# A change to a kernel

A Trainium2 kernel in raw Bass. Each change is traced through the code before it is run; then its result is given, and at the end why.

## The inputs

From the reference program:

~~~python
D_MODEL = 1024
BATCH = 1
SEQ = 512
DEPTH = 2
N_MIXERS = 2
N_RET_LAYERS = (DEPTH + 1) // 2
N_CONV_LAYERS = DEPTH // 2
RET_HEADS = 4
RET_DK = 256
RET_DV = 512
RET_QK = RET_HEADS * RET_DK
RET_V = RET_HEADS * RET_DV
RET_IN = 2 * RET_QK + 2 * RET_V
RET_CHUNK = 128
ROPE_BASE = 10000.0
CONV_WIDTH = 31
MOE_GROUPS = 4
MOE_EXPERTS_PER_GROUP = 8
MOE_EXPERTS = MOE_GROUPS * MOE_EXPERTS_PER_GROUP
MOE_TOPK = 2
MOE_FF = 512
MOE_BLOCK = 128
NORM_EPS = 1e-6
kernel_name = "hybrid_retention_conformer_hmoe"
_drawn_inputs = setup_inputs
def setup_inputs(seed: int = 0) -> dict:
    key = jax.random.key(seed)
    ks = iter(jax.random.split(key, 32))
    D = D_MODEL
    f32 = jnp.float32
    def nrm(shape, scale):
        return jax.random.normal(next(ks), shape, f32) * scale
    x = jax.random.normal(next(ks), (BATCH, SEQ, D), f32)
    offs = jax.random.randint(next(ks), (BATCH, 1), 0, 1024, dtype=jnp.int32)
    positions = (jnp.arange(SEQ, dtype=jnp.int32)[None, :] + offs).astype(jnp.int32)
    return {
        "x": x,
        "positions": positions,
        "norm_mix_g": 1.0 + nrm((DEPTH, D), 0.01),
        "norm_ffn_g": 1.0 + nrm((DEPTH, D), 0.01),
        "ret_w_in": nrm((N_RET_LAYERS, D, RET_IN), D ** -0.5),
        "ret_head_g": 1.0 + nrm((N_RET_LAYERS, RET_V), 0.01),
        "ret_w_out": nrm((N_RET_LAYERS, RET_V, D), RET_V ** -0.5),
        "conv_w_pw1": nrm((N_CONV_LAYERS, D, 2 * D), D ** -0.5),
        "conv_b_pw1": nrm((N_CONV_LAYERS, 2 * D), 0.01),
        "conv_w_dw": nrm((N_CONV_LAYERS, CONV_WIDTH, D), CONV_WIDTH ** -0.5),
        "conv_b_dw": nrm((N_CONV_LAYERS, D), 0.01),
        "conv_ln_g": 1.0 + nrm((N_CONV_LAYERS, D), 0.01),
        "conv_ln_b": nrm((N_CONV_LAYERS, D), 0.01),
        "conv_w_pw2": nrm((N_CONV_LAYERS, D, D), D ** -0.5),
        "conv_b_pw2": nrm((N_CONV_LAYERS, D), 0.01),
        "moe_w_rg": nrm((DEPTH, D, MOE_GROUPS), D ** -0.5),
        "moe_b_rg": nrm((DEPTH, MOE_GROUPS), 0.01),
        "moe_w_re": nrm((DEPTH, D, MOE_EXPERTS), D ** -0.5),
        "moe_b_re": nrm((DEPTH, MOE_EXPERTS), 0.01),
        "moe_w_gate": nrm((DEPTH, MOE_EXPERTS, D, MOE_FF), D ** -0.5),
        "moe_w_up": nrm((DEPTH, MOE_EXPERTS, D, MOE_FF), D ** -0.5),
        "moe_w_down": nrm((DEPTH, MOE_EXPERTS, MOE_FF, D), MOE_FF ** -0.5),
        "final_norm_g": 1.0 + nrm((D,), 0.01),
    }
def setup_inputs(seed=0):
    import zlib
    import numpy as np
    out = dict(_drawn_inputs(seed))
    spreads = {}
    factors = {'ret_head_g': 12.794,
     'conv_b_pw1': 3.908,
     'conv_b_dw': 3.539,
     'conv_ln_g': 33.315,
     'conv_ln_b': 32.31,
     'conv_b_pw2': 21.432,
     'moe_b_rg': 15.118,
     'final_norm_g': 32.057,
     'norm_ffn_g': 5.572,
     'moe_b_re': 4.593}
    for name, (base, spread) in spreads.items():
        noise = np.random.default_rng([zlib.crc32(name.encode()), seed]).standard_normal(out[name].shape)
        drawn = base * np.exp(spread * noise) if base else spread * noise
        out[name] = jnp.asarray(drawn.astype(out[name].dtype))
    for name, factor in factors.items():
        out[name] = (out[name] * factor).astype(out[name].dtype)
    return out
~~~

## The kernel

This version passes the check below. Parts that the changes do not touch are left out, as marked.

~~~python
from contextlib import ExitStack
import numpy as np
import concourse.bass as bass
from concourse import mybir
ALU = mybir.AluOpType
ACT = mybir.ActivationFunctionType
F32 = mybir.dt.float32
F32R = mybir.dt.float32r
I32 = mybir.dt.int32
U32 = mybir.dt.uint32
AX = mybir.AxisListType.X
P = 128
S = 512
D = 1024
NT = S // P
KT = D // P
HEADS, DK, DV = 4, 256, 512
QK, RV = HEADS * DK, HEADS * DV
WIDTH = 31
# ... lines 20 to 25 left out
BLK = 32
QW = D // 4
GRP = 8
NBLK = 72
# ... lines 30 to 33 left out
NWT = 4
TILES = 8
C_ID, C_TRI, C_ONE, C_IOTA, C_MOD = 0, 128, 256, 384, 456
C_INV, C_QOFF, C_REV4, C_REV32, C_A = 584, 585, 586, 590, 622
C_EYE, C_HALVES, NCONST = 630, 662, 698
G_MIX, G_FFN, G_HEAD, B_PW1, B_DW, LN_G, LN_B, W_DW = 0, 16, 32, 48, 64, 72, 80, 88
G_ROWS = W_DW + KT * WIDTH
NPAR = G_ROWS + NL * KT
# ... lines 42 to 44 left out
HELD = (15, 13)
# ... lines 46 to 52 left out
        self.eng, self.sem, self.n = eng, sem, 0
# ... lines 54 to 61 left out
def program(nc, x_in, pos_in, const_in, decay_in, par_in, w_qk, w_v, w_g, w_out, w_pw1, w_pw2, b_pw2,
            w_router, b_router, w_gu0, w_gu1, w_down, g_final, tok_in, out):
    with ExitStack() as ctx:
        def sb(name, shape, dt=F32):
            return ctx.enter_context(nc.sbuf_tensor(name, shape, dt))
        def sem(name):
            return ctx.enter_context(nc.semaphore(name))
# ... lines 69 to 72 left out
        ps = ctx.enter_context(nc.psum_tensor("ps", [P, 8, 512], F32))
# ... lines 74 to 78 left out
        area_a_at = next_tensor()
        area_a = sb("area_a", [P, 4096])
        area_b_at = next_tensor()
        area_b = sb("area_b", [P, KT * (S + PAD)])
        area_c_at = next_tensor()
        area_c = sb("area_c", [P, 6144])
        trig_at = next_tensor()
        trig = sb("trig", [P, 2, S])
        const = sb("const", [P, NCONST])
        par = sb("par", [P, NPAR])
        wr = sb("wr", [P, NL, KT, NG + NE])
        bias_2 = sb("bias_2", [P, D])
# ... lines 91 to 112 left out
        oT_hi = over("oT_hi", [P, NT, S], area_a_at, 2048)
        oT_lo = over("oT_lo", [P, NT, S], area_c_at, 2048)
# ... lines 115 to 121 left out
        ident = const[:, C_ID:C_ID + P]
        ones = const[:, C_ONE:C_ONE + P]
        eps = small[:, 0:1]
        ss = small[:, 4:8]
        rt = small[:, 8:12]
        rstd = small[:, 12:16]
        group_exp = small[:, 48:64]
        expert_exp = small[:, 16:20]
        ss_first, ss_bias = small[:, 41:45], small[:, 20:24]
# ... lines 131 to 137 stand in the diff
        sg = area_b[:, 2048:4096].rearrange("p (j s) -> p j s", j=NT)
        uT = area_b[:, :].rearrange("p (c s) -> p c s", c=KT)
        qT = area_c[:, 0:1024].rearrange("p (d s) -> p d s", d=2)
        kT = area_c[:, 1024:2048].rearrange("p (d s) -> p d s", d=2)
        tmp = area_c[:, 2048:4096].rearrange("p (d s) -> p d s", d=4)
        ang, turns, low, wrap = (tmp[:, n, :] for n in range(4))
        sin, cos = trig[:, 0, :], trig[:, 1, :]
        decay = area_c[:, 4096:6144].rearrange("p (h s) -> p h s", h=HEADS)
        z = area_c[:, 0:4096].rearrange("p (c s) -> p c s", c=KT)
# ... lines 147 to 167 left out
        gfin = bias_2[:, :]
# ... lines 169 to 171 left out
        const_loaded = sem("const_loaded")
        first_loaded = sem("first_loaded")
        decay_loaded = sem("decay_loaded")
        par_loaded = sem("par_loaded")
        router_loaded = sem("router_loaded")
        pos_loaded = sem("pos_loaded")
        gfin_loaded = sem("gfin_loaded")
        out_stored = sem("out_stored")
        dve_link = sem("dve_link")
        act_link = sem("act_link")
        root_ready = sem("root_ready")
        x_root_ready, x_scale_ready = sem("x_root_ready"), sem("x_scale_ready")
        xn_ready = sem("xn_ready")
        hT_mm = sem("hT_mm")
        hT_even = sem("hT_even")
        hT_odd = sem("hT_odd")
        hi_ready, lo_ready, tile_used = sem("hi_ready"), sem("lo_ready"), sem("tile_used")
        hThi_ready, hTlo_ready, oTlo_ready = sem("hThi_ready"), sem("hTlo_ready"), sem("oTlo_ready")
# ... lines 190 to 212 stand in the diff
            both(n) for n in ("slots_hot", "slots_spread", "tok_loaded", "slot_known", "tok_hot", "y_split", "y_rounded", "first_mm", "second_mm", "added"))
        gu_half = both("gu_half")
        hgT_ready, gu_mm, silu_ready, act_ready, aT_ready, y_mm = (
            both(n) for n in ("hgT_ready", "gu_mm", "silu_ready", "act_ready", "aT_ready", "y_mm"))
# ... lines 217 to 221 left out
        in_conv = [32, 32, 16, 16, 0, 0, 0, 0, 0]
        ret_tiles = HEADS * 4 * TILES
        pw1_tiles = 4 * TILES
        def diagonal(c, n):
# ... lines 226 to 232 stand in the diff
            def load_slot(s, w):
                sp.dma_start(places[s], w).then_inc(slot_loaded[s], 16)
            qk_all, v_all, g_all, o_all = (w.rearrange("h p c -> (h p) c") for w in (w_qk, w_v, w_g, w_out))
            sp.dma_start(const[:, :], const_in).then_inc(const_loaded, 16)
            for i in range(NT):
                sp.dma_start(x[:, i, :], x_in[i * P:(i + 1) * P, :]).then_inc(x_loaded[i], 16)
            sp.dma_start(ring[:, 0, 0:1024], w_qk[0, :, 0:1024]).then_inc(first_loaded, 16)
            sp.dma_start(ring[:, 0, 1024:SLOT], w_qk[0, :, 1024:SLOT]).then_inc(slot_loaded[0], 16)
            sp.dma_start(area_b[:, 0:S].bitcast(I32), pos_in.partition_broadcast(P)).then_inc(pos_loaded, 16)
            load_slot(1, w_v[0])
# ... lines 243 to 249 stand in the diff
            with sp.Fori(1, HEADS) as h:
                sp.wait_ge(lo_ready, 4 * TILES * h - 3 * TILES)
                load_slot(0, qk_all[bass.ds(h * P, P), :])
                sp.wait_ge(lo_ready, 4 * TILES * h - 2 * TILES)
                load_slot(1, v_all[bass.ds(h * P, P), :])
                sp.wait_ge(lo_ready, 4 * TILES * h - TILES)
                load_slot(2, g_all[bass.ds(h * P, P), :])
                sp.wait_ge(lo_ready, 4 * TILES * h)
                load_slot(3, o_all[bass.ds(h * P, P), :])
            def first_experts(l, tiles):
                sources = [(w_gu0, 0), (w_gu1, 0), (w_down, 0), (w_gu0, 1), (w_gu1, 1), (w_down, 1)]
                for s, (w, e) in enumerate(sources):
                    if s < 4:
                        sp.wait_ge(lo_ready, tiles[s])
                    elif s == 4:
                        sp.wait_ge(tile_used, NWT + tiles[4])
                    load_slot(s, w[l, e])
            first_experts(0, [ret_tiles - n * TILES for n in (3, 2, 1, 0, 0)])
            for l in range(NL):
# ... lines 269 to 272 left out
                    load_slot(6, w_gu0[l, 2])
                    load_slot(7, w_gu1[l, 2])
                sp.wait_ge(logitT_mm[l], 1)
                load_slot(8, w_down[l, 2])
# ... lines 277 to 284 stand in the diff
                        upto = sp.value_load(cum[0:1, bass.ds(DEPTH * turn + (n - 2), 1)], min_val=1, max_val=NBLK - 1)
                        e = DEPTH * turn + n
                        sp.wait_ge(gu_half[l], upto)
                        load_slot(s_gu0, gu0_l[bass.ds(e * P, P), :])
                        sp.wait_ge(gu_mm[l], upto)
                        load_slot(s_gu1, gu1_l[bass.ds(e * P, P), :])
                        sp.wait_ge(y_mm[l], upto)
                        load_slot(s_down, down_l[bass.ds(e * P, P), :])
# ... lines 293 to 310 left out
                if l == 0:
                    for n in range(2):
                        sp.wait_ge(lo_ready, ret_tiles + (n + 1) * TILES)
                        load_slot(n, w_pw2[n])
                    split = ret_tiles + pw1_tiles
                    sp.wait_ge(lo_ready, split)
# ... lines 317 to 360 left out
        def _(act):
# ... lines 362 to 371 left out
            def norm_hi(n, m, gain, tiles=range(KT)):
                for k in tiles:
                    act.wait_ge(hT_mm, KT * n + k + 1)
                    nc.scalar.activation(hT_hi[:, k, :], ps[:, k, :], ACT.Copy,
                                         scale=par[:, gain + k:gain + k + 1]).then_inc(hThi_ready, 1)
            def first_half(added, count):
                for i in range(NT):
                    act.wait_ge(added, count + i + 1)
                    link.sent(nc.scalar.activation(area_a[:, i * 512:(i + 1) * 512], x[:, i, 0:512], ACT.Square,
                                                   accum_out=ss_first[:, i:i + 1]))
                link.wait()
                link.done(nc.scalar.activation(ss_bias, ss_first, ACT.Identity, bias=eps, scale=1.0 / D))
            def turned_x(n, added, count):
                def turned(k):
# ... lines 386 to 391 left out
                def root(i):
                    nc.scalar.activation(rt[:, i:i + 1], ss[:, i:i + 1], ACT.Sqrt, bias=ss_bias[:, i:i + 1],
                                         scale=1.0 / D).then_inc(root_ready, 1)
# ... lines 395 to 407 left out
            def expert_norm(l):
                nc.scalar.activation(small[:, 40:41], small[:, 0:1], ACT.Exp)
                act.wait_ge(rstd_ready[l], 1)
# ... lines 411 to 413 left out
            def expert_blocks(l):
                act.wait_ge(exp_arg[l], 1)
                nc.scalar.activation(group_exp, group_exp, ACT.Exp).then_inc(exp_ready[l], 1)
                act.wait_ge(exp_arg[l], 2)
                nc.scalar.activation(expert_exp, expert_exp, ACT.Exp).then_inc(exp_ready[l], 1)
                act.wait_ge(slots_hot[l], 1)
                nc.scalar.copy(slot_hot_r[:, :, :].rearrange("p j (g s) -> p j g s", g=4),
                               hgT[:, :, :].unsqueeze(2).to_broadcast([P, 8, 4, BLK])).then_inc(slots_spread[l], 1)
                act.wait_ge(cum_ready[l], 1)
                total = act.value_load(cum[0:1, NE:NE + 1], min_val=NE, max_val=NBLK - 1)
                act.wait_ge(idx_ready[l], 1)
                with act.Fori(0, total) as t:
                    act.wait_ge(gu_mm[l], t + 1)
                    nc.scalar.activation(sg_e[:, :], ps[:, 2, 0:P], ACT.Silu).then_inc(silu_ready[l], 1)
                    act.wait_ge(y_mm[l], t + 1)
                    act.wait_ge(second_mm[l], t + 1)
                    nc.scalar.activation(y_hi[:, :], ps[:, 3, P:P + QW], ACT.Copy,
                                         scale=slots[:, bass.ds(t + NBLK, 1)]).then_inc(y_rounded[l], 1)
            act.dma_start(par[:, :], par_in).then_inc(par_loaded, 16)
            act.wait_ge(pad_zero, 1)
            nc.scalar.activation(small[:, 40:41], small[:, 0:1], ACT.Copy, scale=small[:, 1:2])
# ... lines 435 to 441 stand in the diff
                if h == 0:
                    act.wait_ge(first_loaded, 16)
                    split(0, 0, 1)
                    norm_hi(0, 0, G_MIX, range(2, 3))
                    split(0, 1, 2)
                    norm_hi(0, 0, G_MIX, range(3, KT))
                    act.wait_ge(slot_loaded[0], 16)
                    split(0, 2, NWT)
# ... lines 450 to 452 left out
                if h == 0:
                    for i in range(NT):
                        act.wait_ge(x_loaded[i], 16)
                        link.sent(nc.scalar.activation(xn[:, i, :], x[:, i, :], ACT.Square,
                                                       accum_out=x_ss[:, i:i + 1]))
                    act.wait_ge(pad_zero, 1)
                    link.wait()
                    nc.scalar.activation(x_rt, x_ss, ACT.Sqrt, bias=eps, scale=1.0 / D).then_inc(x_root_ready, 1)
# ... lines 461 to 465 left out
                split(1, 0, TILES)
                act.wait_ge(slot_loaded[2], 16 * h + 16)
                split(2, 0, NWT)
                act.wait_ge(tile_used, 4 * TILES * h + (2 * TILES + NWT))
                if h == 0:
                    act.wait_ge(x_scale_ready, 1)
                for i in range(NT):
                    nc.scalar.activation(v[:, i, :], ps[:, B + i, :], ACT.Copy, scale=x_rstd2[:, i:i + 1]) \
                        .then_inc(v_ready, 1)
# ... lines 475 to 496 stand in the diff
            expert_blocks(0)
            def split_conv(first, last):
                for n in range(first, last):
                    if n % TILES == 0:
                        s = n // TILES % 4
                        act.wait_ge(slot_loaded[s], expert_base(1, s) - in_conv[s] + (16 if n < pw1_tiles else 32))
                    split_hi(ret_tiles + n, n % NWT, n // TILES % 4, tile_column(False, n % TILES))
            split_conv(0, 2)
            nc.scalar.activation(small[:, 40:41], small[:, 0:1], ACT.Sqrt)
# ... lines 506 to 510 left out
            for j in range(4):
                split_conv((j + 1) * TILES, (j + 1) * TILES + NWT)
                act.wait_ge(tile_used, ret_tiles + (j + 1) * TILES + NWT)
                for c in (2 * j, 2 * j + 1):
                    if c >= 2:
                        act.wait_ge(u_ready, c - 1)
                    nc.scalar.activation(sig[:, c % 2, :], ps[:, 4 * (j % 2) + 2 + c % 2, :], ACT.Sigmoid,
                                         bias=par[:, B_PW1 + KT + c:B_PW1 + KT + c + 1]).then_inc(sig_ready, 1)
# ... lines 519 to 521 left out
            for c in range(4):
                nc.scalar.activation(z[:, c, :], ps[:, c, :], ACT.Identity,
                                     bias=par[:, B_DW + c:B_DW + c + 1]).then_inc(z_ready, 1)
            act.wait_ge(half_mm, 1)
            nc.scalar.copy(sums, ps[:, 0, :]).then_inc(half_ready, 1)
            act.wait_ge(shift_mm, 1)
            nc.scalar.activation(shift, ps[:, 1, :], ACT.Copy, scale=-2.0 / (BLK * D)).then_inc(shift_ready, 1)
            for c in range(4):
                act.wait_ge(shifted, c + 1)
                nc.scalar.activation(z_squares[:, c, :], z[:, c, :], ACT.Square).then_inc(squared, 1)
            act.wait_ge(conv_mm, 2)
            for c in (4, 5):
                nc.scalar.activation(z[:, c, :], ps[:, c, :], ACT.Identity,
                                     bias=par[:, B_DW + c:B_DW + c + 1]).then_inc(z_ready, 1)
# ... lines 536 to 542 left out
            nc.scalar.activation(mean.rearrange("p (g s) -> p g s", g=4), ps[:, 4:8, 0:P], ACT.Copy,
                                 scale=1.0 / BLK).then_inc(mean_ready, 1)
            for k in range(KT):
                act.wait_ge(zn_ready, k + 1)
                nc.scalar.activation(z[:, k, :], z[:, k, :], ACT.Silu, bias=par[:, LN_B + k:LN_B + k + 1],
                                     scale=par[:, LN_G + k:LN_G + k + 1]).then_inc(zh_ready, 1)
# ... lines 549 to 559 left out
        def _(pe):
# ... lines 561 to 583 left out
            def product(number, bank, weights_stand, operand=None, begin=True, last=True, tiles=range(TILES),
                        split=None, turned=None, done=None):
                tokens = operand or (hT_hi, hT_lo)
                for k in tiles:
                    w = (w_hi[:, k % NWT, :], w_lo[:, k % NWT, :])
                    pe.wait_ge(lo_ready, number(k) + 1)
                    if split is not None:
                        pe.wait_ge(hThi_ready, split[0] + k + 1)
                        pe.wait_ge(hTlo_ready, split[0] + k + 1)
                    if turned is not None:
                        pe.wait_ge(oT_ready, turned + (k + 1))
                        pe.wait_ge(oTlo_ready, turned + (k + 1))
                    row = k % 4 if operand else k
                    for m in range(4):
                        if split is not None and k == tiles[0] and 0 < m < split[1]:
                            pe.wait_ge(hTlo_ready, split[0] + m + 1)
                        cols = slice(m * P, (m + 1) * P)
                        start, stop = begin and k == tiles[0], last and k == tiles[-1]
                        if weights_stand:
                            ins = three(ps[:, bank + m, :], [t[:, cols] for t in w], [t[:, row, :] for t in tokens],
                                        start, stop)
                        else:
                            ins = three(ps[:, bank + m, :], [t[:, row, cols] for t in tokens], w, start, stop)
                        if done is not None and k == tiles[-1] and m < 3:
                            ins.then_inc(done, 1)
                    ins.then_inc(tile_used, 1)
# ... lines 610 to 650 left out
            def put_rows(half, bank, done):
                for i in range(2):
                    cols = slice((2 * half + i) * P, (2 * half + i + 1) * P)
                    for n, part in enumerate((y_hi, y_lo)):
                        for g in range(4):
                            rows = slice(32 * g, 32 * g + 32)
                            last = nc.tensor.matmul(ps[:, bank + g, i * QW:(i + 1) * QW], slot_tok[rows, cols],
                                                    part[rows, :], start=(i == 0 and n == 0), stop=(i == 1 and n == 1),
                                                    tile_position=(32 * g, 0))
                last.then_inc(done, 1)
            def one_block(l, t, turn, s_gu0, s_gu1, s_down):
# ... lines 662 to 664 left out
                for n, (s, done) in enumerate(((s_gu0, gu_half), (s_gu1, gu_mm))):
                    pe.wait_ge(slot_loaded[s], 16 * turn + (expert_base(l, s) + 16))
                    for k in range(KT // 2):
                        for g in range(4):
                            last = nc.tensor.matmul(ps[32 * g:32 * g + 32, 2, 0:256], hgT[:, n * (KT // 2) + k, :],
                                                    gate_up[n][:, k, :, g * P:(g + 1) * P],
                                                    start=(n == 0 and k == 0), stop=(n == 1 and k == KT // 2 - 1),
                                                    tile_position=(0, 32 * g))
# ... lines 673 to 712 left out
            pe.sem_inc(tile_used, NWT)
            pe.wait_ge(const_loaded, 16)
            for i in range(NT):
                pe.wait_ge(x_loaded[i], 16)
                for k in range(KT):
                    last = nc.tensor.transpose(ps[:, k, i * P:(i + 1) * P], x[:, i, k * P:(k + 1) * P], ident)
                    if i == NT - 1:
# ... lines 720 to 763 stand in the diff
            pe.wait_ge(combined, 2)
            stay_awake(0, 1)
            pe.wait_ge(combined, NT)
            turn_norm(2)
            for j in range(4):
                if j >= 2:
                    pe.wait_ge(u_ready, 2 * j - 2)
                product(lambda k: ret_tiles + j * TILES + k, 4 * (j % 2), True, split=(KT, 4))
            def sum_channels(bank, tiles, first, begin, end):
# ... lines 773 to 791 left out
            for m in range(ROUNDS):
                pe.wait_ge(u_ready, (6, 8)[m])
                for n in range(WIDTH - HELD[m]):
                    if m == 1 and n == 5:
                        pe.wait_ge(z_ready, 4)
# ... lines 797 to 847 left out
        def _(dve):
# ... lines 849 to 906 left out
            def route(l):
# ... lines 908 to 987 left out
                dve.wait_ge(idx_mm[l], 1)
# ... lines 989 to 998 left out
                V.sem_inc(idx_ready[l], 1)
# ... lines 1000 to 1003 left out
            def expert_blocks(l, n):
                total = dve.value_load(cum[0:1, NE:NE + 1], min_val=NE, max_val=NBLK - 1)
                with dve.Fori(0, total) as t:
# ... lines 1007 to 1018 left out
                    add_tile(3, 4).then_inc(added[l], 1)
                    dve.wait_ge(y_rounded[l], t + 1)
                    V.scalar_tensor_tensor(out=y_lo[:, :], in0=ps[:, 3, P:P + QW],
# ... lines 1022 to 1028 stand in the diff
                    dve.wait_ge(added[l], 4 * total + (i + 1))
                    add_tile(i, 4 if i > 1 else 0).then_inc(combined, 1)
                    if i > 1:
                        scale_norm(n, [i - 2])
# ... lines 1033 to 1037 left out
            V.sem_inc(x_added, 4)
            norm_lo(0, 0, G_MIX, range(KT // 2, KT))
            V.sem_inc(x_added, 4)
# ... lines 1041 to 1045 left out
            link.done(V.tensor_scalar(turns, turns, ROUND, None, ALU.subtract))
            for n, part in enumerate(TURN):
                link.done(V.scalar_tensor_tensor(out=ang, in0=turns, scalar=-part, in1=ang, op0=ALU.mult, op1=ALU.add))
            V.tensor_scalar(sin, ang, PI, -PI, ALU.min, ALU.max).then_inc(trig_arg, 1)
            link.done(V.tensor_scalar(low, ang, TWO_PI / 4, None, ALU.add))
            link.done(V.tensor_scalar(wrap, low, PI, -TWO_PI, ALU.is_gt, ALU.mult))
            link.done(V.tensor_tensor(low, low, wrap, ALU.add))
            V.tensor_scalar(cos, low, PI, -PI, ALU.min, ALU.max).then_inc(trig_arg, 1)
            dve.wait_ge(x_root_ready, 1)
# ... lines 1055 to 1114 stand in the diff
            for n, lot in ((0, range(KT)), (DIAGS, range(4, KT))):
                for c in lot:
                    at = W_DW + c * WIDTH + HELD[c // 4] + n
                    many = min(DIAGS, WIDTH - HELD[c // 4] - n)
                    dst = diag_more[:, c::KT, :][:, 0:many, :] if n else diag[:, c, 0:many, :]
                    V.tensor_tensor(dst, const[:, C_EYE:C_EYE + BLK].unsqueeze(1).to_broadcast([P, many, BLK]),
                                    par[:, at:at + many].unsqueeze(2).to_broadcast([P, many, BLK]),
                                    ALU.mult).then_inc(diag_ready, 1)
            link.wait()
            def glu(j):
                for c in (2 * j, 2 * j + 1):
                    dve.wait_ge(sig_ready, c + 1)
                    V.scalar_tensor_tensor(out=uT[:, c, PAD:PAD + S], in0=ps[:, 4 * (j % 2) + c % 2, :],
                                           scalar=par[:, B_PW1 + c:B_PW1 + c + 1], in1=sig[:, c % 2, :],
                                           op0=ALU.add, op1=ALU.mult).then_inc(u_ready, 1)
            glu(0)
            taps = steps = 0
            for m in range(ROUNDS):
                for pair in range(2):
                    if m == 1:
                        dve.wait_ge(u_ready, 6 + 2 * pair)
                    last = [0, 0]
                    for k in range(HELD[m]):
                        if m == 1 and pair == 1 and k == 8:
                            dve.wait_ge(shift_ready, 1)
                            for c in range(4):
                                V.tensor_tensor(z[:, c, :], z[:, c, :], shift, ALU.add).then_inc(shifted, 1)
                        for c in (2 * pair, 2 * pair + 1):
# ... lines 1143 to 1145 left out
                            if steps in (1, 1 + 2 * HELD[0]):
                                dve.wait_ge(u_ready, 2 + 2 * pair)
                            at = W_DW + (4 * m + c) * WIDTH + k
# ... lines 1149 to 1233 left out
    decay = np.zeros((HEADS, P, S), np.float64)
    for h in range(HEADS):
        decay[h] = np.where(gap >= 0, (1.0 - 2.0 ** (-5.0 - h)) ** np.maximum(gap, 0), 0.0) * DK ** -0.5
# ... lines 1237 to 1241 left out
    const, decay = shape_constants()
# ... lines 1243 to 1249 left out
    par = np.concatenate([columns(a["norm_mix_g"]), columns(a["norm_ffn_g"]), columns(a["ret_head_g"]),
                          columns(a["conv_b_pw1"]), columns(crossed(a["conv_b_dw"])),
                          columns(crossed(a["conv_ln_g"])), columns(crossed(a["conv_ln_b"])), taps,
                          strips(a["norm_ffn_g"])], axis=1)
# ... lines 1254 to 1283 left out
~~~

## The check

Each version is built for the chip and then run in the instruction-level simulator with its race detector on. The run must end, and the outputs must be finite and agree with the reference within bounds. A version can fail by a data race, a semaphore race, a deadlock, NaN or inf, wrong values, a read of memory that it has not written, or a refusal by the build. The simulator fills memory that was never written with NaN and refuses most reads of bytes that still belong to an earlier tile. The race detector takes semaphore waits and drains, with what follows from them, as order. Queue order serves between TensorE's matmuls and transposes, except in the row-tile case below; on another engine it does not order a compute instruction's write after an earlier compute instruction's read, whatever the distance. It also counts as data races, when nothing orders them, two engines on one PSUM bank and 32-partition quadrant, reads included; two matmuls from different row tiles of one tiling mode into one bank and quadrant; and two Pool instructions in which different Q7 cores both read or both write the same 16 partitions, the cores being counted from each operand's start partition. A wait on an engine's compute instruction covers its earlier compute instructions. Most reads of SBUF or PSUM bytes last written under another tensor's name are refused, padding included.

## Change 1, to the kernel above

~~~diff
--- before.py
+++ after.py
@@ -131,7 +131,9 @@
         x_rstd, x_rstd2, x_eps, x_ss, x_rt = (small[:, n:n + 4] for n in range(20, 40, 4))
         xn = area_a[:, :].rearrange("p (i d) -> p i d", i=NT)
         sT = area_a[:, 0:2048].rearrange("p (j s) -> p j s", j=NT)
-        squares = area_a[:, 2048:4096].rearrange("p (f s) -> p f s", f=NT)
+        squares = area_c[:, 0:2048].rearrange("p (f s) -> p f s", f=NT)
+        square_sums = area_c[:, 0:S]
+        x_rstd_rows = bias_2[:, 0:S]
         diag = area_a[:, :].rearrange("p (c n i) -> p c n i", c=KT, n=DIAGS)
         diag_more = trig[:, :, :].rearrange("p a (m i) -> p (a m) i", i=BLK)
         v = area_b[:, 0:2048].rearrange("p (j s) -> p j s", j=NT)
@@ -190,23 +192,26 @@
         combined = sem("combined")
         trig_arg = sem("trig_arg")
         trig_ready = sem("trig_ready")
-        sc_mm, pv_mm, tr_mm = (sem(n) for n in ("sc_mm", "pv_mm", "tr_mm"))
+        sc_mm, pv_mm = (sem(n) for n in ("sc_mm", "pv_mm"))
         rot_ready, sT_ready, on_ready, x_added = (
             sem(n) for n in ("rot_ready", "sT_ready", "on_ready", "x_added"))
         v_ready, sg_ready, oroot_ready, oT_ready = (
             sem(n) for n in ("v_ready", "sg_ready", "oroot_ready", "oT_ready"))
-        act_head, dve_head, dve_norm = sem("act_head"), sem("dve_head"), sem("dve_norm")
+        dve_head, dve_norm = sem("dve_head"), sem("dve_norm")
+        rstd_spread, rows_mm, rows_copied = sem("rstd_spread"), sem("rows_mm"), sem("rows_copied")
+        g_scaled, o_squared, sums_o, sums_copied, sums_turned, o_var = (
+            sem(n) for n in ("g_scaled", "o_squared", "sums_o", "sums_copied", "sums_turned", "o_var"))
         diag_ready, held_ready, conv_mm, zv_ready, half_mm, half_ready, shift_mm, shift_ready, shifted, squared_v, sums_mm, mean_known, mean_ready, scale_known, scale_mm = (
             sem(n) for n in ("diag_ready", "held_ready", "conv_mm", "zv_ready", "half_mm", "half_ready", "shift_mm", "shift_ready", "shifted", "squared_v", "sums_mm", "mean_known", "mean_ready", "scale_known", "scale_mm"))
-        sig_ready, u_ready, z_ready, mean_mm, centred, squared, var_ready, var_mm, lnroot_ready, zn_ready, \
+        sig_ready, u_ready, z_ready, mean_mm, centred, squared, var_ready, lnroot_ready, zn_ready, \
             zh_ready, pw2_mm, x2_added, pad_zero, dve_conv = (
-                sem(n) for n in ("sig_ready", "u_ready", "z_ready", "mean_mm", "centred", "squared", "var_ready", "var_mm",
+                sem(n) for n in ("sig_ready", "u_ready", "z_ready", "mean_mm", "centred", "squared", "var_ready",
                                  "lnroot_ready", "zn_ready", "zh_ready", "pw2_mm", "x2_added", "pad_zero",
                                  "dve_conv"))
         def both(name):
             return sems(name, NL)
-        wts_ready, rstd_ready, logitT_ready, logitT_mm, logit_mm, exp_arg, exp_ready, onehot_ready, rank_mm, cum_ready, spread_ready, idx_mm, idx_ready = (
-            both(n) for n in ("wts_ready", "rstd_ready", "logitT_ready", "logitT_mm", "logit_mm", "exp_arg", "exp_ready", "onehot_ready", "rank_mm", "cum_ready",
+        rstd_ready, logitT_ready, logitT_mm, logit_mm, exp_arg, exp_ready, onehot_ready, rank_mm, cum_ready, spread_ready, idx_mm, idx_ready = (
+            both(n) for n in ("rstd_ready", "logitT_ready", "logitT_mm", "logit_mm", "exp_arg", "exp_ready", "onehot_ready", "rank_mm", "cum_ready",
                               "spread_ready", "idx_mm", "idx_ready"))
         hot_step, rows_known, pick_mm, staged = (both(n) for n in ("hot_step", "rows_known", "pick_mm", "staged"))
         slots_hot, slots_spread, tok_loaded, slot_known, tok_hot, y_split, y_rounded, first_mm, second_mm, added = (
@@ -226,7 +231,7 @@
             return diag[:, c, n, :] if n < DIAGS else diag_more[:, (n - DIAGS) * KT + c, :]
         def tile_column(output, k):
             return (k % 4) * D + (k // 4) * 512 if output else k * 512
-        banks_of = [(0, 4), (4, 0)]
+        A, B = 0, 4
         block = ctx.enter_context(nc.Block())
         @block.sync
         def _(sp):
@@ -243,7 +248,6 @@
             sp.dma_start(decay[:, :, :], decay_in.rearrange("h p s -> p h s")).then_inc(decay_loaded, 16)
             load_slot(2, w_g[0])
             sp.dma_start(wr[:, :, :, :], w_router).then_inc(router_loaded, 16)
-            sp.dma_start(bias_2[:, :], b_pw2.partition_broadcast(P)).then_inc(router_loaded, 16)
             sp.dma_start(bias_r[:, :, :].rearrange("p l e -> p (l e)"), b_router.partition_broadcast(P)) \
                 .then_inc(router_loaded, 16)
             load_slot(3, w_out[0])
@@ -277,8 +281,7 @@
                 sp.wait_ge(cum_ready[l], 1)
                 sp.wait_ge(idx_mm[l], 1)
                 sp.dma_start(tok_number, tok_in.partition_broadcast(P)).then_inc(tok_loaded[l], 16)
-                if l == 1:
-                    sp.dma_start(gfin, g_final.partition_broadcast(P)).then_inc(gfin_loaded, 16)
+                sp.dma_start(bias_2[:, :], (g_final if l else b_pw2).partition_broadcast(P)).then_inc(gfin_loaded, 16)
                 with sp.Fori(1, LOOPED // DEPTH) as turn:
                     for n in range(DEPTH):
                         s_gu0, s_gu1, s_down = slots_of[n]
@@ -435,7 +438,6 @@
             act.wait_ge(par_loaded, 16)
             norm_hi(0, 0, G_MIX, range(0, 2))
             for h in range(HEADS):
-                A, B = banks_of[h % 2]
                 def split(s, first, last):
                     for k in range(first, last):
                         split_hi(4 * TILES * h + (s * TILES + k), k % NWT, s, tile_column(s == 3, k))
@@ -475,22 +477,21 @@
                 split(2, NWT, TILES)
                 act.wait_ge(slot_loaded[3], 16 * h + 16)
                 split(3, 0, NWT)
-                act.wait_ge(tile_used, 4 * TILES * h + (3 * TILES + NWT))
-                for i in range(NT):
-                    nc.scalar.activation(sg[:, i, :], ps[:, A + i, :], ACT.Silu, scale=x_rstd[:, i:i + 1]) \
-                        .then_inc(sg_ready, 1)
-                for i in range(NT):
-                    act.wait_ge(pv_mm, 4 * h + (i + 1))
-                    nc.scalar.activation(squares[:, i, :], ps[:, B + i, :], ACT.Square,
-                                         accum_out=ss[:, i:i + 1]).then_inc(act_head, 1)
-                    act.wait_ge(act_head, 4 * h + (i + 1))
-                    nc.scalar.activation(rt[:, i:i + 1], ss[:, i:i + 1], ACT.Sqrt, bias=x_eps[:, i:i + 1],
-                                         scale=1.0 / DV).then_inc(oroot_ready, 1)
                 for f in range(NT):
-                    act.wait_ge(tr_mm, 4 * h + (f + 1))
-                    nc.scalar.activation(oT_hi[:, f, :], ps[:, A + f, :], ACT.Copy,
-                                         scale=par[:, 4 * h + G_HEAD + f:4 * h + G_HEAD + f + 1]).then_inc(oT_ready, 1)
-                split(3, NWT, TILES)
+                    act.wait_ge(g_scaled, 4 * h + (f + 1))
+                    nc.scalar.activation(sg[:, f, :], sg[:, f, :], ACT.Silu).then_inc(sg_ready, 1)
+                for f in range(NT):
+                    act.wait_ge(pv_mm, 4 * h + (f + 1))
+                    nc.scalar.activation(squares[:, f, :], ps[:, B + f, :], ACT.Square).then_inc(o_squared, 1)
+                    act.wait_ge(on_ready, 4 * h + (f + 1))
+                    nc.scalar.copy(oT_hi[:, f, :], sg[:, f, :]).then_inc(oT_ready, 1)
+                split(3, NWT, NWT + 1)
+                act.wait_ge(sums_o, h + 1)
+                nc.scalar.copy(square_sums, ps[:, B, :]).then_inc(sums_copied, 1)
+                split(3, NWT + 1, NWT + 3)
+                act.wait_ge(o_var, h + 1)
+                nc.scalar.activation(rt, ss, ACT.Sqrt).then_inc(oroot_ready, 1)
+                split(3, NWT + 3, TILES)
             first_half(x_added, 8 * HEADS)
             turned_x(1, x_added, 8 * HEADS + 4)
             expert_norm(0)
@@ -720,44 +721,56 @@
                         last.then_inc(hT_mm, 1)
             pe.wait_ge(hTlo_ready, 1)
             stay_awake(0, 3)
-            with pe.Fori(0, HEADS // 2) as pair:
-                for odd in range(2):
-                    h, A, B = 2 * pair + odd, *banks_of[odd]
-                    def tile(s):
-                        return lambda k: 4 * TILES * h + (s * TILES + k)
-                    pe.wait_ge(x_added, 8 * h + 4)
-                    product(tile(0), A, True, split=(0, 4))
-                    pe.wait_ge(x_added, 8 * h + 8)
-                    product(tile(1), B, False)
-                    pe.wait_ge(rot_ready, 4 * h + 4)
-                    product(tile(2), A, False, last=False, tiles=range(TILES // 2))
+            for h in range(HEADS):
+                def tile(s):
+                    return lambda k: 4 * TILES * h + (s * TILES + k)
+                pe.wait_ge(x_added, 8 * h + 4)
+                if h == 0:
+                    product(tile(0), A, True, split=(0, 4), last=False, tiles=range(TILES - 1))
+                    pe.wait_ge(x_added, 8)
+                    pe.wait_ge(rstd_spread, NT)
+                    nc.tensor.matmul(ps[:, B + 3, :], ones, sg[:, 0, :], start=True, stop=True).then_inc(rows_mm, 1)
+                    product(tile(0), A, True, split=(0, 0), begin=False, tiles=range(TILES - 1, TILES))
+                    pe.wait_ge(rows_copied, 1)
+                else:
+                    product(tile(0), A, True)
+                pe.wait_ge(x_added, 8 * h + 8)
+                product(tile(1), B, False)
+                pe.wait_ge(rot_ready, 4 * h + 4)
+                product(tile(2), A, True, last=False, tiles=range(TILES // 2))
+                for j in range(NT):
+                    pe.wait_ge(v_ready, 4 * h + (j + 1))
+                    for d in range(2):
+                        last = nc.tensor.matmul(ps[:, B + j, 0:S - j * P], kT[:, d, j * P:(j + 1) * P],
+                                                qT[:, d, j * P:S], start=(d == 0), stop=(d == 1))
+                    last.then_inc(sc_mm, 1)
+                product(tile(2), A, True, begin=False, tiles=range(TILES // 2, TILES))
+                pe.wait_ge(sT_ready, 4 * h + 4)
+                for f in range(NT):
                     for j in range(NT):
-                        pe.wait_ge(v_ready, 4 * h + (j + 1))
-                        for d in range(2):
-                            last = nc.tensor.matmul(ps[:, B + j, 0:S - j * P], kT[:, d, j * P:(j + 1) * P],
-                                                    qT[:, d, j * P:S], start=(d == 0), stop=(d == 1))
-                        last.then_inc(sc_mm, 1)
-                    product(tile(2), A, False, begin=False, tiles=range(TILES // 2, TILES))
-                    pe.wait_ge(sT_ready, 4 * h + 4)
-                    for i in range(NT):
-                        for j in range(i + 1):
-                            last = nc.tensor.matmul(ps[:, B + i, :], sT[:, j, i * P:(i + 1) * P], v[:, j, :],
-                                                    start=(j == 0), stop=(j == i))
-                        last.then_inc(pv_mm, 1)
-                    for i in range(NT):
-                        pe.wait_ge(on_ready, 4 * h + (i + 1))
-                        if i == 0:
-                            pe.wait_ge(sg_ready, 4 * h + 4)
-                        for f in range(NT):
-                            last = nc.tensor.transpose(ps[:, A + f, i * P:(i + 1) * P], sg[:, i, f * P:(f + 1) * P],
-                                                       ident)
-                            if i == NT - 1:
-                                last.then_inc(tr_mm, 1)
-                    for n, at in enumerate((B, A)):
-                        if n:
-                            pe.wait_ge(oTlo_ready, 4 * h + 4)
-                        product(tile(3), at, False, operand=(oT_hi, oT_lo), tiles=range(4 * n, 4 * n + 4),
-                                turned=(4 * h if n == 0 else None))
+                        last = nc.tensor.matmul(ps[:, B + f, j * P:S], v[:, j, f * P:(f + 1) * P], sT[:, j, j * P:S],
+                                                start=(j == 0), stop=(j == NT - 1))
+                    last.then_inc(pv_mm, 1)
+                pe.wait_ge(g_scaled, 4 * h + 4)
+                gated = (oT_hi, oT_lo)
+                product(tile(3), A, False, operand=gated, tiles=range(0, 1), turned=4 * h, last=False)
+                pe.wait_ge(o_squared, 4 * h + 4)
+                pe.wait_ge(on_ready, 4 * h + 1)
+                for f in range(NT):
+                    last = nc.tensor.matmul(ps[32 * f:32 * f + 32, B, :], ones[:, 0:BLK], squares[:, f, :], start=True,
+                                            stop=True, tile_position=(0, 32 * f))
+                last.then_inc(sums_o, 1)
+                product(tile(3), A, False, operand=gated, tiles=range(1, 3), turned=4 * h, begin=False, last=False)
+                pe.wait_ge(sums_copied, h + 1)
+                pe.wait_ge(on_ready, 4 * h + 2)
+                for i in range(NT):
+                    last = nc.tensor.matmul(ps[:, B + 1, i:i + 1], square_sums[:, i * P:(i + 1) * P],
+                                            const[:, C_EYE:C_EYE + 1], start=True, stop=True)
+                last.then_inc(sums_turned, 1)
+                product(tile(3), A, False, operand=gated, tiles=range(3, 4), turned=4 * h, begin=False)
+                pe.wait_ge(on_ready, 4 * h + 4)
+                pe.wait_ge(o_var, h + 1)
+                product(tile(3), B, False, operand=gated, tiles=range(4, 8))
             turn_x(x_added, 8 * HEADS + 8)
             route(0)
             experts(0)
@@ -1022,7 +1035,7 @@
                                            scalar=slots[:, bass.ds(t + NBLK, 1)], in1=y_hi[:, :].bitcast(F32),
                                            op0=ALU.mult, op1=ALU.subtract).then_inc(y_split[l], 1)
                 if l == 1:
-                    dve.wait_ge(gfin_loaded, 16)
+                    dve.wait_ge(gfin_loaded, 32)
                 for i in range(NT):
                     if i % 2 == 0:
                         dve.wait_ge(second_mm[l] if i else first_mm[l], total + 1)
@@ -1055,60 +1068,77 @@
             link.done(V.reciprocal(x_rstd, x_rt))
             V.tensor_scalar(x_eps, x_ss, EPS / D, EPS * EPS, ALU.mult, ALU.add)
             V.tensor_tensor(x_rstd2, x_rstd, x_rstd, ALU.mult).then_inc(x_scale_ready, 1)
+            for i in range(NT):
+                V.tensor_scalar(sg[:, 0, i * P:(i + 1) * P], ident, x_rstd[:, i:i + 1], None, ALU.mult) \
+                    .then_inc(rstd_spread, 1)
+            dve.wait_ge(rows_mm, 1)
+            V.tensor_copy(x_rstd_rows, ps[:, B + 3, :]).then_inc(rows_copied, 1)
             link.sent(V.tensor_copy(coef_r[:, 0, :], const[:, C_A:C_A + 8]))
             for n, at in enumerate((C_TRI, C_ONE)):
                 link.sent(V.tensor_copy(counting[:, n, :], const[:, at:at + P]))
-            dve.wait_ge(router_loaded, 48)
+            dve.wait_ge(router_loaded, 32)
             for l in range(NL):
                 gains = par[:, G_FFN + KT * l:G_FFN + KT * (l + 1)].unsqueeze(2).to_broadcast([P, KT, NG + NE])
                 link.done(V.tensor_tensor(wr[:, l], wr[:, l], gains, ALU.mult))
             dve.wait_ge(trig_ready, 1)
             dve.wait_ge(decay_loaded, 16)
-            with dve.Fori(0, HEADS // 2) as pair:
-                for odd in range(2):
-                    h, A, B = 2 * pair + odd, *banks_of[odd]
-                    for n, dst in enumerate((qT, kT)):
-                        lo, hi = ps[:, A + 2 * n, :], ps[:, A + 2 * n + 1, :]
-                        if n == 0:
-                            dve.wait_ge(tile_used, 4 * TILES * h + (TILES + NWT))
-                        if n == 1:
-                            dve.wait_ge(rot_ready, 4 * h + 2)
-                        V.tensor_tensor(tmp[:, 0, :], lo, cos, ALU.mult)
-                        V.tensor_tensor(tmp[:, 1, :], hi, sin, ALU.mult)
-                        V.tensor_tensor(tmp[:, 2, :], lo, sin, ALU.mult)
-                        V.tensor_tensor(tmp[:, 3, :], hi, cos, ALU.mult).then_inc(dve_head, 1)
-                        dve.wait_ge(dve_head, 2 * h + (n + 1))
-                        V.tensor_tensor(dst[:, 0, :], tmp[:, 0, :], tmp[:, 1, :], ALU.subtract).then_inc(rot_ready, 1)
-                        V.tensor_tensor(dst[:, 1, :], tmp[:, 2, :], tmp[:, 3, :], ALU.add).then_inc(rot_ready, 1)
-                    for j in range(NT):
-                        dve.wait_ge(sc_mm, 4 * h + (j + 1))
-                        V.tensor_tensor(sT[:, j, j * P:S], ps[:, B + j, 0:S - j * P],
-                                        decay[:, bass.ds(h, 1), 0:S - j * P].rearrange("p a s -> p (a s)"),
-                                        ALU.mult).then_inc(sT_ready, 1)
-                    for i in range(NT):
-                        dve.wait_ge(oroot_ready, 4 * h + (i + 1))
-                        V.reciprocal(rstd[:, i:i + 1], rt[:, i:i + 1]).then_inc(dve_norm, 1)
-                        dve.wait_ge(dve_norm, 4 * h + (i + 1))
-                        dve.wait_ge(sg_ready, 4 * h + (i + 1))
-                        V.scalar_tensor_tensor(out=sg[:, i, :], in0=ps[:, B + i, :], scalar=rstd[:, i:i + 1],
-                                               in1=sg[:, i, :], op0=ALU.mult, op1=ALU.mult).then_inc(on_ready, 1)
-                    for f in range(NT):
-                        dve.wait_ge(oT_ready, 4 * h + (f + 1))
-                        V.scalar_tensor_tensor(out=oT_lo[:, f, :], in0=ps[:, A + f, :],
-                                               scalar=par[:, bass.ds(4 * h + (G_HEAD + f), 1)],
-                                               in1=oT_hi[:, f, :].bitcast(F32), op0=ALU.mult, op1=ALU.subtract) \
-                            .then_inc(oTlo_ready, 1)
-                    for m in range(8):
-                        i, n = m % 4, m // 4
-                        if i == 0:
-                            dve.wait_ge(tile_used, 4 * TILES * h + (3 * TILES + 4 * (n + 1) + NWT))
-                        V.tensor_tensor(x[:, i, n * 512:(n + 1) * 512], x[:, i, n * 512:(n + 1) * 512], ps[:, (A if n else B) + i, :],
-                                        ALU.add).then_inc(x_added, 1)
+            dve.wait_ge(rows_copied, 1)
+            with dve.Fori(0, HEADS) as h:
+                for n, dst in enumerate((qT, kT)):
+                    lo, hi = ps[:, A + 2 * n, :], ps[:, A + 2 * n + 1, :]
+                    if n == 0:
+                        dve.wait_ge(tile_used, 4 * TILES * h + (TILES + NWT))
+                    if n == 1:
+                        dve.wait_ge(rot_ready, 4 * h + 2)
+                    V.tensor_tensor(tmp[:, 0, :], lo, cos, ALU.mult)
+                    V.tensor_tensor(tmp[:, 1, :], hi, sin, ALU.mult)
+                    V.tensor_tensor(tmp[:, 2, :], lo, sin, ALU.mult)
+                    V.tensor_tensor(tmp[:, 3, :], hi, cos, ALU.mult).then_inc(dve_head, 1)
+                    dve.wait_ge(dve_head, 2 * h + (n + 1))
+                    V.tensor_tensor(dst[:, 0, :], tmp[:, 0, :], tmp[:, 1, :], ALU.subtract).then_inc(rot_ready, 1)
+                    V.tensor_tensor(dst[:, 1, :], tmp[:, 2, :], tmp[:, 3, :], ALU.add).then_inc(rot_ready, 1)
+                for j in range(NT):
+                    dve.wait_ge(sc_mm, 4 * h + (j + 1))
+                    V.tensor_tensor(sT[:, j, j * P:S], ps[:, B + j, 0:S - j * P],
+                                    decay[:, bass.ds(h, 1), 0:S - j * P].rearrange("p a s -> p (a s)"),
+                                    ALU.mult).then_inc(sT_ready, 1)
+                dve.wait_ge(tile_used, 4 * TILES * h + (3 * TILES + NWT))
+                for f in range(NT):
+                    V.tensor_tensor(sg[:, f, :], ps[:, A + f, :], x_rstd_rows, ALU.mult).then_inc(g_scaled, 1)
+                def gate_head(f):
+                    dve.wait_ge(pv_mm, 4 * h + (f + 1))
+                    dve.wait_ge(sg_ready, 4 * h + (f + 1))
+                    V.scalar_tensor_tensor(out=sg[:, f, :], in0=ps[:, B + f, :],
+                                           scalar=par[:, bass.ds(4 * h + (G_HEAD + f), 1)], in1=sg[:, f, :],
+                                           op0=ALU.mult, op1=ALU.mult).then_inc(on_ready, 1)
+                def gated_lo(f):
+                    dve.wait_ge(oT_ready, 4 * h + (f + 1))
+                    V.tensor_tensor(oT_lo[:, f, :], sg[:, f, :], oT_hi[:, f, :].bitcast(F32), ALU.subtract) \
+                        .then_inc(oTlo_ready, 1)
+                gate_head(0)
+                for f in range(NT):
+                    if f + 1 < NT:
+                        gate_head(f + 1)
+                    gated_lo(f)
+                dve.wait_ge(sums_turned, h + 1)
+                V.scalar_tensor_tensor(out=ss, in0=ps[:, B + 1, 0:NT], scalar=1.0 / DV, in1=x_eps, op0=ALU.mult,
+                                       op1=ALU.add).then_inc(o_var, 1)
+                dve.wait_ge(oroot_ready, h + 1)
+                V.reciprocal(rstd, rt).then_inc(dve_norm, 1)
+                dve.wait_ge(dve_norm, h + 1)
+                for m in range(8):
+                    i, n = m % 4, m // 4
+                    if i == 0:
+                        dve.wait_ge(tile_used, 4 * TILES * h + (3 * TILES + 4 * (n + 1) + NWT))
+                    V.scalar_tensor_tensor(out=x[:, i, n * 512:(n + 1) * 512], in0=ps[:, (B if n else A) + i, :],
+                                           scalar=rstd[:, i:i + 1], in1=x[:, i, n * 512:(n + 1) * 512],
+                                           op0=ALU.mult, op1=ALU.add).then_inc(x_added, 1)
             dve.wait_ge(x_added, 8 * HEADS + 8)
             turned_x(1)
             route(0)
             expert_blocks(0, 2)
             norm_lo(2, 1, G_MIX + KT)
+            dve.wait_ge(gfin_loaded, 16)
             for i in range(NT):
                 link.sent(V.tensor_tensor(x[:, i, :], x[:, i, :], bias_2[:, :], ALU.add))
             link.sent(V.memset(uT[:, :, 0:PAD], 0.0))
~~~

### Trace

1. The hunks in order.
- Views: `squares` moves from `area_a[:, 2048:4096]` to `area_c[:, 0:2048]`. New are `square_sums` (`area_c[:, 0:S]`) and `x_rstd_rows` (`bias_2[:, 0:S]`).
- Semaphores: `tr_mm`, `act_head`, `var_mm` and `wts_ready` go. `rstd_spread`, `rows_mm`, `rows_copied`, `g_scaled`, `o_squared`, `sums_o`, `sums_copied`, `sums_turned` and `o_var` come.
- `banks_of` becomes the fixed `A, B = 0, 4`.
- SP: the early `bias_2` load goes. It is now loaded per layer on `gfin_loaded`.
- ACT: Silu runs in place on `sg`, squares are taken per channel tile, `oT_hi` is copied from `sg`, and one root is taken per head.
- PE: a static head loop, the rows matmul, g and the values with channels on partitions, and column-tiled sums. The transposes go.
- DVE: `gfin_loaded` 32, the `x_rstd` spread, `router_loaded` 32, `g_scaled`, `gate_head`, `gated_lo`, the variance, and a scaled residual add. A wait on `gfin_loaded` 16 comes before the bias add.

2. Where `squares` and `square_sums` lie. They cover `qT` (0:1024) and `kT` (1024:2048). ACT writes `squares[:, 0, :]` after `pv_mm` 4h+1. PE increments that after the score matmuls, so `qT` and `kT` have been read. DVE rewrites `qT` in head h+1, after `dve.wait_ge(sums_turned, h + 1)`, and `sums_turned` follows PE's reads of both views. `square_sums` overwrites `squares[:, 0, :]` after `sums_o`, whose matmuls read it. Every access goes by the `area_c` name. This holds.

3. `x_rstd_rows`. DVE writes `ident * x_rstd[:, i]` into `sg[:, 0, :]`, four pieces of 128 columns. With `ones` stationary, each output row of bank 7 holds x_rstd by token. Is bank 7 free of the hT reads? The tiles 0 to 6 cover only `hTlo_ready` 7, but `rstd_spread` 4 is on DVE instructions issued after `norm_lo`, and such a wait covers the earlier ones. `rows_copied` is awaited by PE before v goes into B, and by DVE before the heads. PE needs nothing from DVE's head loop to reach `rows_mm`, so no cycle shows here. The lines around ACT's first root are partly left out.

4. `bias_2`. Its last read as rows is in head 3. The load for l=0 follows `cum_ready[0]` and `idx_mm[0]`, after the heads. DVE waits for 16 before adding it. The l=1 load follows `cum_ready[1]`, hence that wait and the add, and 32 is awaited before the final use. The two DMAs are never in flight together. `router_loaded` now receives two DMAs, 32, matching the printed wait.

5. Values of g and o. `product(tile(2), A, True)` gives [channel, token], so `x_rstd_rows` is the right factor. For o, j=0 writes 0:512, then j=1 writes 128:512, j=2 writes 256:512 and j=3 writes 384:512, accumulating on bits set by j=0. The head gain column 4h+G_HEAD+f is per partition, as it must be.

6. The sums. Quadrant f of bank 4 gets the channel sum of `squares[:, f, :]`, 32 rows each. The column `const[:, C_EYE:C_EYE + 1]`, if it marks one row per 32, as its use for the diagonals suggests, picks four rows, so bank 5 columns 0..3 hold the token sums. Its fill is in unprinted lines. `ss = sum/DV + x_eps`, then root and reciprocal, is the former formula. Applying it at the residual add is valid because the projection is linear per token. x_added 1..4 release A and 5..8 release B, matching PE's waits of 8h+4 and 8h+8.

7. Progress in head 0. ACT's `split(3, NWT, NWT + 1)` needs tile 24 used, and PE's first piece of tile(3) gives it. `split(3, 5..6)` needs tiles 25 and 26, which PE runs after `sums_o` and before waiting on `sums_copied`. The last piece, tile 27, needs only split work already done, and `sums_turned` precedes it. `o_var` then frees ACT, whose last split feeds PE's B half. No deadlock on the printed lines.

8. Bank 4 reuse. Before the sums overwrite it, PE waits `o_squared` 4h+4 and `on_ready` 4h+1, so ACT's and DVE's reads of bank 4 are both done. Bank 5 waits `on_ready` 4h+2, and the B projection waits `on_ready` 4h+4. Against TensorE the writes are ordered.

9. The two readers against each other. ACT:
`act.wait_ge(pv_mm, 4 * h + (f + 1))`, then `activation(squares[:, f, :], ps[:, B + f, :], ACT.Square).then_inc(o_squared, 1)`.
DVE in `gate_head(f)`:
`dve.wait_ge(pv_mm, 4 * h + (f + 1))`, `dve.wait_ge(sg_ready, 4 * h + (f + 1))`, then `scalar_tensor_tensor(... in0=ps[:, B + f, :] ...)`.
Both read bank 4+f, all four quadrants. Does something order them?

10. Head 0, f=0. ACT issues four Silus (`sg_ready` 1..4), waits `pv_mm` 1 and reads bank 4. DVE, having finished `g_scaled` 1..4, waits `pv_mm` 1 and `sg_ready` 1 and reads bank 4. `sg_ready` comes from Silus before the Square, so it says nothing of the Square. DVE never waits on `o_squared`; only PE does. ACT waits on `on_ready` 1 only after its Square is issued. No chain runs either way.

11. f=1. ACT's Square follows `on_ready` 1. DVE calls `gate_head(1)` before `gated_lo(0)`, needing `pv_mm` 2 and `sg_ready` 2. Bank 5 has two unordered readers as well. f=3: `gate_head(3)` runs after `gated_lo(1)`, which waits `oT_ready` 2. That is the copy after Square(1), not Square(3). ACT's Square(3) waits `on_ready` 3, which is gate 2. Again unordered, and the same holds in every head.

12. Would two reads be forgiven? The Trainium skill's page "PSUM — Partial Sum Buffer" states that ScalarE and VectorE on one bank and quadrant at once raise `PSUM_COLLISION`, reads against reads included, and the check counts this as a data race. The replaced code had DVE wait on `oroot_ready`, which followed the Square through `act_head`. That wait left with the block, and no other stands in its place.

13. Remaining places. The `sg` reuse in the next head follows DVE's wait on `oT_ready` 4h+4. In-place Silu follows `g_scaled`. ACT's copy of bank 4 after `sums_o` follows ACT's wait on `on_ready` 4h+4, and DVE's next PSUM read waits for `sums_turned`, which PE raises only after its wait on `sums_copied`. `scalar_tensor_tensor` in the residual add and in the variance has one PSUM input each, which is legal.

14. Weighing. The arithmetic, the PE-side bank hand-overs and the progress check hold on the printed lines. The fault is the pair ACT Square and DVE `gate_head(f)` on bank 4+f, first in head 0 at f=0, with no semaphore between them on any schedule. No earlier refusal or stall was found, so the race detector is expected to report a data race on a PSUM bank.

Verdict before the run: it fails with a data race (chance of passing: 4 in 100).

### Result

The version failed with a data race.

~~~text
PsumBankConflict: PSUM bank conflict (core 0): DVE READ(ps) and the earlier Activation READ(ps) both use PSUM bank 4, partitions 0-31, and nothing orders them: the earlier instruction is Activation instruction #53 and engine DVE is only synchronized with Activation instructions through #49.
Prior Instruction I-843 : ACT Activation wait:S[pv_mm]>=1 out=[dt.float32@area_c_set:[[6144, 128], [1, 512]]] in=[dt.float32@ps_set+2048:[[4096, 128], [1, 512]], 0, 1, 0] func=ActivationFunctionType.Square  update:S[o_squared]++1
Current Instruction I-6926 : DVE TensorScalarPtr out=[dt.float32@area_b_set+2048:[[4336, 128], [1, 512]]] in=[dt.float32@ps_set+2048:[[4096, 128], [1, 512]], dt.float32@par_set:R[DVE_tmp_6931][[352, 128], [1, 1]], dt.float32@area_b_set+2048:[[4336, 128], [1, 512]]] op0=AluOpType.mult reverse0=False op1=AluOpType.mult reverse1=False apply_transpose=False is_tensor_scalar_addr=False is_scalar_tensor_tensor=True is_tensor_tensor_scan=False negate_second_output=False  update:S[on_ready]++1
~~~

## Trying a fix

Steps 9 and 10 found this. I-843 is ACT's Square, read of bank 4, updating `o_squared` to 1; I-6926 is DVE's `gate_head(0)`, covered only through Activation #49 where the Square is #53. The repair must make each `gate_head(f)` wait for Square f.

~~~diff
--- before.py
+++ after.py
@@ -1108,4 +1108,5 @@
                 def gate_head(f):
                     dve.wait_ge(pv_mm, 4 * h + (f + 1))
+                    dve.wait_ge(o_squared, 4 * h + (f + 1))
                     dve.wait_ge(sg_ready, 4 * h + (f + 1))
                     V.scalar_tensor_tensor(out=sg[:, f, :], in0=ps[:, B + f, :],
~~~

`o_squared` rises once per Square, four per head, so 4h+f+1 names Square f and orders both readers of bank 4+f in every head. The new risk is a cycle: Square f+1 waits only for gate f and its own values, and `gated_lo(f)` needs only the copy before Square f+1, so none closes. The bank hand-overs, `area_c` reuse and loads hold on printed lines; a fault hidden behind the first, or in left-out lines, remains possible. Chance of passing: 82 in 100.

The patched version passed the check.

The run confirms that Square f now precedes `gate_head(f)` on bank 4+f in every head and that the added wait closes no cycle in the simulator; the patched version was not run on a chip. The patch cures the fault. It gives up the overlap of the two reads and the freedom of the gate to read first. The sentence before the patch that the repair must make each gate wait for its Square is too strict: on the printed lines, ACT's wait on `on_ready` moved above the Square would order each pair the other way round; that form was not run. The waits on `pv_mm` and `sg_ready` beside it are now implied but harmless. No other printed place needs the same mend.

## Why change 1 failed

The deciding rule is in the check and on the Trainium skill's page "PSUM — Partial Sum Buffer": two engines on one bank and quadrant conflict when nothing orders them, reads included. Before the change, DVE's wait on `oroot_ready` stood for the Square, since the Sqrt that raised it was queued behind a wait on `act_head`.

On a chip (not run), the skill page says overlapping reads raise `PSUM_COLLISION`, status 1004, and mostly return wrong data. Nothing in the failing code keeps the reads apart.

The trace in hindsight. The forecast before the first run was right, and steps 9 and 10 decided it. The patched version's pass settles in the simulator the doubts of steps 3, 6 and 7: the left-out lines around ACT's first root, the fill of the `C_EYE` column, and progress through head 0. Steps 3 and 6 rested partly on such lines. The message does not name the conflicts for f=1 and f=3 in step 11, but the same added wait covers them.

To carry over. When a rewrite lets ScalarE and VectorE both read one PSUM bank and quadrant, look for a wait, direct or through a chain, that puts one engine's read after the other's; the semaphore may be raised by the read itself or by a later compute instruction of its engine. A shared wait on the matmul, or on earlier work of the other engine, does not order the reads.
